# A change to a kernel

A Trainium2 kernel in Tile for eight cores. Each change is traced through the code before it is run; then its result is given, and at the end why.

## The inputs

From the reference program:

~~~python
D_MODEL = 1024
BATCH = 1
SEQ = 1024
DEPTH = 1
N_META = 16
BLOCK = 128
META_PAD = BLOCK - N_META
RET_HEADS = 4
RET_DK = D_MODEL // 8
RET_DV = D_MODEL // 4
DIFF_HEADS = 8
DIFF_HD = D_MODEL // 16
DIFF_VD = 2 * DIFF_HD
CONV_WIDTH = D_MODEL
CONV_K = 3
N_BRANCH = 3
BRANCH_W = D_MODEL
D_FF = 4 * D_MODEL
EPS = 1e-6
NEG_INF = -1e30
IN_WIDTHS = (RET_HEADS * RET_DK, RET_HEADS * RET_DK, RET_HEADS * RET_DV, RET_HEADS * RET_DV,
             2 * DIFF_HEADS * DIFF_HD, 2 * DIFF_HEADS * DIFF_HD, DIFF_HEADS * DIFF_VD,
             CONV_WIDTH, CONV_WIDTH, CONV_WIDTH, N_BRANCH * D_MODEL)
D_IN = sum(IN_WIDTHS)
kernel_name = "hybrid_retention_diffattn_shortconv_block"
_drawn_inputs = setup_float32
def setup_float32(seed: int = 0) -> dict:
    key = jax.random.key(0)
    ks = jax.random.split(key, 13)
    nrm = jax.random.normal
    f32 = jnp.float32
    return {
        "x": nrm(ks[0], (BATCH, SEQ, D_MODEL), f32),
        "meta_tokens": nrm(ks[1], (N_META, D_MODEL), f32),
        "norm1_w": 1.0 + 0.02 * nrm(ks[2], (DEPTH, D_MODEL), f32),
        "w_in": nrm(ks[3], (DEPTH, D_MODEL, D_IN), f32) * D_MODEL ** -0.5,
        "conv_w": nrm(ks[4], (DEPTH, CONV_K, CONV_WIDTH), f32) * CONV_K ** -0.5,
        "diff_lambda": 0.1 * nrm(ks[5], (DEPTH, 4, DIFF_HD), f32),
        "diff_subln_w": 1.0 + 0.02 * nrm(ks[6], (DEPTH, DIFF_VD), f32),
        "w_branch": nrm(ks[7], (DEPTH, N_BRANCH, BRANCH_W, D_MODEL), f32) * BRANCH_W ** -0.5,
        "w_out": nrm(ks[8], (DEPTH, D_MODEL, D_MODEL), f32) * D_MODEL ** -0.5,
        "norm2_w": 1.0 + 0.02 * nrm(ks[9], (DEPTH, D_MODEL), f32),
        "w_up": nrm(ks[10], (DEPTH, D_MODEL, D_FF), f32) * D_MODEL ** -0.5,
        "w_down": nrm(ks[11], (DEPTH, D_FF, D_MODEL), f32) * D_FF ** -0.5,
        "final_norm_w": 1.0 + 0.02 * nrm(ks[12], (D_MODEL,), f32),
    }
def setup_float32(seed=0):
    import zlib
    import numpy as np
    out = dict(_drawn_inputs(seed))
    spreads = {}
    factors = {'diff_subln_w': 7.148, 'norm2_w': 3.545, 'final_norm_w': 2.875}
    for name, (base, spread) in spreads.items():
        noise = np.random.default_rng([zlib.crc32(name.encode()), seed]).standard_normal(out[name].shape)
        drawn = base * np.exp(spread * noise) if base else spread * noise
        out[name] = __import__('jax').numpy.asarray(drawn.astype(out[name].dtype))
    for name, factor in factors.items():
        out[name] = (out[name] * factor).astype(out[name].dtype)
    return out
def setup_inputs():
    return {k: jnp.asarray(v).astype(jnp.bfloat16) for k, v in setup_float32(0).items()}
~~~

## The kernel

This version passes the check below.

~~~python
import contextlib
import numpy as np
import ml_dtypes
import concourse.bass as bass
import concourse.tile as tile
from concourse import mybir
from concourse.libnrt import ArmIdentity, get_dma_mask_from_physical
BF = mybir.dt.bfloat16
F32 = mybir.dt.float32
ACT = mybir.ActivationFunctionType
ALU = mybir.AluOpType
AX = mybir.AxisListType
T = 1040
NM = 16
EPS = 1e-6
NB = 8
GRP = [list(range(8))]
def input_shard_spec():
    return {"conv_w": (None, None, ("core_a", "core_b", "hbm"))}
def _chip_peers():
    arms = [ArmIdentity(k, n=512) for k in range(512)]
    at = {(a.node_id_4, a.logical): a.pa for a in arms}
    return {int(a): [at[a.node_id_4, a.logical - a.logical % 8 + r] for r in range(8)] for a in arms}
def _consts():
    bf = ml_dtypes.bfloat16
    sq = np.zeros((128, 256), np.float32)
    sq[:, 0:128] = np.eye(128)
    q = np.arange(128)
    sq[:, 128:256] = np.where(q[:, None] >= q[None, :], 0.0, -1e30)
    pos = np.arange(T, dtype=np.float64)
    kaug = np.zeros((8, 2, T), np.float64)
    for h in range(8):
        slope = 2.0 ** (-(h + 1))
        kaug[h, 0] = slope * 32 * (pos // 32)
        kaug[h, 1] = slope * (pos % 32)
    ret = np.zeros((8, 128, 260), np.float32)
    i = np.arange(128, dtype=np.float64)
    for c in range(8):
        h = c // 2
        lg = np.log1p(-np.exp2(-5.0 - h))
        d = i[None, :] - i[:, None]
        ks = 128.0 ** -0.5
        ret[c, :, 0:128] = np.where(d >= 0, ks * np.exp(lg * np.maximum(d, 0)), 0.0)
        ret[c, :, 128:256] = np.exp(lg * (i + 1.0))[None, :]
        ret[c, :, 256] = ks * np.exp(lg * (127.0 - i))
        ret[c, :, 257] = np.exp(lg * 128.0)
        ret[c, 0:16, 258] = ks * np.exp(lg * (127.0 - np.arange(112, 128)))
    return sq.astype(bf), kaug.astype(bf), ret
def kernel(tc, ins, outs):
    nc = tc.nc
    out = outs[0]
    x = ins["x"]
    w_in = ins["w_in"]
    sq_np, kaug_np, ret_np = _consts()
    sq_d = nc.inline_tensor(sq_np, name="c_sq")
    kaug_d = nc.inline_tensor(kaug_np, name="c_kaug")
    ret_d = nc.inline_tensor(ret_np, name="c_ret")
    peers = _chip_peers()
    with tc.tile_pool(name="cst", bufs=1) as cst, \
         tc.tile_pool(name="xch", bufs=1) as xch, \
         tc.tile_pool(name="wst2", bufs=1) as wst2, \
         contextlib.ExitStack() as ctx:
        sq = cst.tile([128, 256], BF, name="sq")
        ident = sq[:, 0:128]
        mbias = sq[:, 128:256]
        rows = cst.tile([32, 128], BF, name="rows")
        colw = cst.tile([128, 32], F32, name="colw")
        rsl = cst.tile([128, 4], F32, name="rsl")
        gate = cst.tile([128, 1], BF, name="gate")
        mhalf = cst.tile([128, 1], F32, name="mhalf")
        ones = cst.tile([128, 128], BF, name="ones")
        gin = xch.tile([128, 8, 3, 128], BF, name="gin")
        din = xch.tile([128, 8, 128], BF, name="din")
        cin = xch.tile([128, 8, 128], BF, name="cin")
        rin = xch.tile([128, 8, 2, 128], BF, name="rin")
        qk = xch.tile([128, 2, T], BF, name="qk")
        def big():
            return wst2.tile([128, 8, 1024], BF, name="big", tag="big", bufs=6)
        nc.gpsimd.memset(mhalf[:], -0.5)
        nc.gpsimd.memset(ones[:], 1.0 / 256)
        def rstd_of(pool, ms, p, tag):
            r = pool.tile([128, 1], F32, name=tag, tag=tag, bufs=4)
            nc.gpsimd.tensor_tensor(r[0:p], ms, mhalf[0:p, 0:1], ALU.pow)
            return r
        with tc.tile_pool(name="sB", bufs=1, side="right") as sB, \
             tc.tile_pool(name="ps", bufs=1, space=bass.MemoryType.PSUM) as ps, \
             tc.collective(replica_groups=GRP, shared_outs=[gin[:], din[:], cin[:], rin[:], qk[:]], sems=5) as cc:
            sem_g, sem_d, sem_c, sem_r, sem_x = cc.sems
            poolA = tc.tile_pool(name="sA", bufs=1, side="left")
            s1 = poolA.__enter__()
            def proj_ps():
                return ps.tile([128, 512], F32, name="pj", tag="pj", bufs=2)
            def tr_ps(tag="trp"):
                return ps.tile([128, 1024], BF, name="trp", tag=tag, bufs=2)
            def xtile(name):
                return s1.tile([128, T], BF, name=name, tag="xt", bufs=4)
            def xtileB(name):
                return sB.tile([128, T], BF, name=name, tag="xtb", bufs=4)
            nc.scalar.dma_start(out=sq[:], in_=sq_d[:, :])
            xs = [s1.tile([128, 2, T], BF, name="xs", tag="S", bufs=2) for i in range(2)]
            xt = [xtile("xt")] + [xs[i // 2][:, i % 2, :] for i in range(4)] + [xtileB("xt") for t in range(4)]
            for t in (1, 2, 0, 3, 4):
                src = ins["meta_tokens"][:, :] if t == 0 else x[0, (t - 1) * 128:t * 128, :]
                nc.sync.dma_start(out=xt[t][0:(NM if t == 0 else 128), 0:1024], in_=src)
            nc.scalar.dma_start(out=rows[0:8, :], in_=ins["norm1_w"][0, :].rearrange("(k p) -> k p", p=128))
            nc.gpsimd.dma_start(out=rows[8:16, :], in_=ins["norm2_w"][0, :].rearrange("(k p) -> k p", p=128))
            nc.gpsimd.dma_start(out=rows[16:19, :], in_=ins["conv_w"][0, :, :])
            nc.gpsimd.dma_start(out=rows[19:20, :], in_=ins["diff_subln_w"][:, :])
            pid = nc.sync.partition_id()
            off = pid * 128
            hoff = (pid // 2) * 128
            wv = w_in[0].rearrange("(k p) n -> p k n", p=128)
            def wtile(pool, tag, bufs, *cols):
                w = pool.tile([128, 8, sum(c[2] for c in cols)], BF, name="w", tag=tag, bufs=bufs)
                at = 0
                for o, b, sz in cols:
                    nc.sync.dma_start(out=w[:, :, at:at + sz], in_=wv[:, :, bass.ds(o + b, sz)])
                    at += sz
                return w
            kq = [s1.tile([128, T], BF, name=f"kq{m}") for m in range(2)]
            qq = [s1.tile([128, 1024], BF, name=f"qq{m}") for m in range(2)]
            for m in range(2):
                nc.vector.memset(qq[m][64:66, :], 1.0)
            rc = s1.tile([128, 260], F32, name="rc")
            w_dq = wtile(s1, "A", 2, (off, 3072, 128))
            w_dk = wtile(s1, "A", 2, (off, 4096, 128))
            w_v = wtile(s1, "wv", 1, (off, 1024, 128), (off, 5120, 128))
            for t in range(5, 9):
                nc.sync.dma_start(out=xt[t][:, 0:1024], in_=x[0, (t - 1) * 128:t * 128, :])
            for m in range(2):
                nc.sync.dma_start(out=kq[m][64:66, :], in_=kaug_d[bass.ds(pid, 1), :, :].rearrange("a r t -> (a r) t"))
            lamt = s1.tile([128, 256], BF, name="lamt", tag="AT", bufs=2)
            nc.sync.dma_start(out=lamt[:], in_=ins["diff_lambda"][0].rearrange("a b -> (a b)").partition_broadcast(128))
            w_rx = wtile(sB, "wc", 2, (hoff + (pid % 2) * 512, 0, 128))
            nc.sync.dma_start(out=rc[:], in_=ret_d[bass.ds(pid, 1), :, :].rearrange("a p n -> (a p) n"))
            w_rg = wtile(sB, "wc", 2, (off, 2048, 128))
            wbr = {}
            def load_wbr(b):
                wbr[b] = big()
                nc.sync.dma_start(out=wbr[b][:], in_=ins["w_branch"][0, b].rearrange("(k p) n -> p k n", p=128))
            w_g = [wtile(sB, "xtb", 4, (pid * 384, 9216 + i * 128, 128)) for i in range(3)]
            w_cb = wtile(sB, "xtb", 4, (off, 6144, 128))
            load_wbr(1)
            load_wbr(0)
            w_cc = wtile(sB, "wc", 2, (off, 7168, 128))
            load_wbr(2)
            w_cx = wtile(sB, "wc", 2, (off, 8192, 128))
            wout = big()
            nc.sync.dma_start(out=wout[:], in_=ins["w_out"][0].rearrange("(k p) n -> p k n", p=128))
            wupv = ins["w_up"][0].rearrange("(k p) n -> p k n", p=128)
            wdnv = ins["w_down"][0].rearrange("(k p) n -> p k n", p=128)
            wup = [big(), big()]
            nc.sync.dma_start(out=wup[0][:], in_=wupv[:, :, 0:1024])
            nc.sync.dma_start(out=wup[1][:], in_=wupv[:, :, 1024:2048])
            META, H0, H1 = (0, NM), (NM, 512), (NM + 512, 512)
            def projT(w, chunks, evac, wo=0):
                for (c0, n) in chunks:
                    pt = proj_ps()
                    for k in range(8):
                        nc.tensor.matmul(pt[:, 0:n], lhsT=w[:, k, wo:wo + 128], rhs=hT[:, k, c0:c0 + n],
                                         start=(k == 0), stop=(k == 7))
                    with tc.high_priority():
                        after = evac(pt, c0, n)
                    if after:
                        after()
            def ev_dq(pt, c0, n):
                nc.scalar.mul(qq[0][0:64, c0 - NM:c0 - NM + n], pt[0:64, 0:n], 0.125)
                nc.scalar.mul(qq[1][0:64, c0 - NM:c0 - NM + n], pt[64:128, 0:n], 0.125)
            def ev_dk(pt, c0, n):
                nc.vector.tensor_copy(kq[0][0:64, c0:c0 + n], pt[0:64, 0:n])
                nc.vector.tensor_copy(kq[1][0:64, c0:c0 + n], pt[64:128, 0:n])
            V = s1.tile([128, 9, 256], BF, name="V")
            def projV(t, eng):
                p = NM if t == 0 else 128
                c0 = 0 if t == 0 else NM + (t - 1) * 128
                pt = proj_ps()
                for k in range(8):
                    nc.tensor.matmul(pt[0:p, 0:256], lhsT=hT[:, k, c0:c0 + p], rhs=w_v[:, k, :], start=(k == 0), stop=(k == 7))
                if eng is nc.scalar:
                    nc.scalar.copy(V[0:p, t, :], pt[0:p, 0:256])
                else:
                    nc.vector.tensor_copy(V[0:p, t, :], pt[0:p, 0:256])
            qdT, kd = xtile("qdT"), xtile("kd")
            qT, kT = qk[:, 0, NM:T], qk[:, 1, :]
            intraT = rc[:, 0:128]
            qdec = rc[:, 128:256]
            rx = xtile("rx")
            def ev_rx(pt, c0, n):
                nc.scalar.copy(rx[:, c0:c0 + n], pt[:, 0:n])
            def exchange_qk():
                for arm in tc.SwitchCoreId([mybir.EngineType.Pool], n=512):
                    rank = arm.logical % 8
                    for to in (rank, rank ^ 1):
                        dst, me = peers[int(arm)][to], peers[int(arm)][rank]
                        mask = get_dma_mask_from_physical(me.phys, dst.phys)
                        assert mask.bit_count() == 16
                        cc.remote_dma(qk[:, rank % 2, :], rx[:], remote_sem=sem_x, pid=dst.pnc, routing_id=dst.rid, dma_engine_mask=mask)
                cc.wait_inc(sem_x, 32, acquire=[qk[:]])
            hT = sB.tile([128, 8, T], BF, name="hT")
            n1 = [colw[:, k:k + 1] for k in range(8)]
            cw = [colw[:, 16 + k:17 + k] for k in range(3)]
            sub_w = colw[:, 19:20]
            trb = {}
            def square(t, eng):
                p = NM if t == 0 else 128
                junk = s1.tile([128, T], BF, name="junk", tag="P", bufs=4)
                ss = s1.tile([128, 1], F32, name="ss", tag="ss", bufs=5)
                if eng is nc.scalar:
                    nc.scalar.activation(junk[0:p, 0:1024], xt[t][0:p, 0:1024], ACT.Square, accum_out=ss[0:p])
                else:
                    nc.vector.scalar_tensor_tensor(junk[0:p, 0:1024], xt[t][0:p, 0:1024], 1.0, xt[t][0:p, 0:1024],
                                                   op0=ALU.mult, op1=ALU.mult, accum_out=ss[0:p])
                nc.gpsimd.tensor_scalar(ss[0:p], ss[0:p], 1.0 / 1024, EPS, op0=ALU.mult, op1=ALU.add)
                nc.gpsimd.tensor_tensor(ss[0:p], ss[0:p], mhalf[0:p, 0:1], ALU.pow)
                return ss
            def scale(t, rs):
                p = NM if t == 0 else 128
                nc.vector.tensor_scalar_mul(xt[t][0:p, 0:1024], xt[t][0:p, 0:1024], rs[0:p])
            def trans(t):
                i = (t - 1) % 4
                if i == 0:
                    for q in range(4):
                        trb[q] = tr_ps("trp" if q < 2 else "sp")
                for k in range(8):
                    o = (k % 2) * 512 + i * 128
                    nc.tensor.transpose(trb[k // 2][:, o:o + 128], xt[t][:, k * 128:(k + 1) * 128], ident)
            def trans_evac(c0, on_act):
                for k in (0, 2, 1, 3, 4, 6, 5, 7):
                    src = trb[k // 2][:, (k % 2) * 512:(k % 2) * 512 + 512]
                    if k // 2 in on_act:
                        nc.scalar.activation(hT[:, k, c0:c0 + 512], src, ACT.Copy, scale=n1[k])
                    else:
                        nc.vector.tensor_scalar_mul(hT[:, k, c0:c0 + 512], src, n1[k])
            with tc.manual_schedule(engines={mybir.EngineType.PE, mybir.EngineType.Activation, mybir.EngineType.DVE, mybir.EngineType.Pool}):
                warm = ps.tile([128, 512], F32, name="ov", tag="ov", bufs=2)
                for i in range(40):
                    nc.tensor.matmul(warm[:, 0:128], lhsT=ones[:], rhs=ones[:], start=True, stop=True)
                cps = proj_ps()
                nc.tensor.matmul(cps[:, 0:8], lhsT=rows[0:8, :], rhs=ident[0:8, 0:8], start=True, stop=True)
                r1 = square(1, nc.scalar)
                r2 = square(2, nc.vector)
                nc.vector.tensor_copy(colw[:, 0:8], cps[:, 0:8])
                r3 = square(3, nc.scalar)
                scale(1, r1)
                trans(1)
                scale(2, r2)
                trans(2)
                r4 = square(4, nc.scalar)
                scale(3, r3)
                trans(3)
                r0 = square(0, nc.scalar)
                scale(4, r4)
                trans(4)
                scale(0, r0)
                trans_evac(NM, (1, 3))
                projT(w_dq, [H0], ev_dq)
                r5 = square(5, nc.scalar)
                mps = tr_ps("ov")
                for k in range(8):
                    nc.tensor.transpose(mps[:, k * 128:k * 128 + NM], xt[0][0:NM, k * 128:(k + 1) * 128], ident[0:NM, 0:NM])
                nc.vector.tensor_mul(hT[:, :, 0:NM], mps[:].rearrange("p (k c) -> p k c", k=8)[:, :, 0:NM],
                                     colw[:, 0:8].unsqueeze(2).to_broadcast([128, 8, NM]))
                r6 = square(6, nc.scalar)
                projT(w_dk, [H0, META], ev_dk)
                r7 = square(7, nc.scalar)
                projV(1, nc.vector)
                scale(5, r5)
                projV(2, nc.vector)
                r8 = square(8, nc.vector)
                trans(5)
                projV(3, nc.scalar)
                scale(6, r6)
                trans(6)
                projV(4, nc.scalar)
                scale(7, r7)
                trans(7)
                projV(0, nc.scalar)
                scale(8, r8)
                trans(8)
                trans_evac(NM + 512, (1, 3))
            projT(w_dq, [H1], ev_dq)
            projT(w_dk, [H1], ev_dk)
            for t in range(5, 9):
                projV(t, nc.scalar)
            cps = tr_ps()
            nc.tensor.transpose(cps[:, 0:20], rows[0:20, :], ident[0:20, 0:20])
            nc.vector.tensor_copy(colw[:, 8:19], cps[:, 8:19])
            nc.vector.tensor_scalar_mul(colw[:, 19:20], cps[:, 19:20], 0.8)
            lamp = s1.tile([128, 2, 64], F32, name="lamp", tag="A", bufs=2)
            lams = s1.tile([128, 4], F32, name="lams")
            lt = lamt[:].rearrange("p (a b c) -> p a b c", a=2, b=2)
            nc.vector.tensor_mul(lamp[:], lt[:, :, 0, :], lt[:, :, 1, :])
            nc.vector.reduce_sum(lams[:, 0:2], lamp[:], axis=AX.X)
            nc.scalar.activation(lams[:, 0:2], lams[:, 0:2], ACT.Exp)
            nc.vector.tensor_sub(lams[:, 2:3], lams[:, 1:2], lams[:, 0:1])
            nc.vector.tensor_scalar_add(lams[:, 2:3], lams[:, 2:3], -0.2)
            nlam = lams[:, 2:3]
            dsend = s1.tile([128, 8, 128], BF, name="dsend", tag="xt", bufs=4)
            bnds = [0, 400, 912, 1040]
            def attn_gen(b):
                n = NM + 128 * (b + 1)
                P = []
                s1t = []
                for m in range(2):
                    S = s1.tile([128, T], F32, name="S", tag="S", bufs=2)
                    mx = s1.tile([128, 4], F32, name="mx", tag="mx", bufs=4)
                    nch = 0
                    for ci in range(3):
                        lo, hi = bnds[ci], min(bnds[ci + 1], n)
                        if lo >= n:
                            break
                        nch += 1
                        sp = ps.tile([128, 512], F32, name="sp", tag="sp", bufs=2)
                        last = hi == n
                        nc.tensor.matmul(sp[:, 0:hi - lo], lhsT=qq[m][0:66, b * 128:(b + 1) * 128], rhs=kq[m][0:66, lo:hi],
                                         start=True, stop=not last)
                        if last:
                            nc.tensor.matmul(sp[:, n - 128 - lo:n - lo], lhsT=ident, rhs=mbias, start=False, stop=True)
                        nc.vector.tensor_scalar(S[:, lo:hi], sp[:, 0:hi - lo], 1.0, -3.0e38, op0=ALU.mult, op1=ALU.max,
                                                accum_out=mx[:, ci:ci + 1])
                    nmx = s1.tile([128, 1], F32, name="nmx", tag="nmx", bufs=4)
                    nc.vector.tensor_reduce(nmx[:], mx[:, 0:nch], axis=AX.X, op=ALU.max, negate=True)
                    Pm = s1.tile([128, T], BF, name="P", tag="P", bufs=4)
                    sm = s1.tile([128, 1], F32, name="sm", tag="sm", bufs=6)
                    nc.scalar.activation(Pm[:, 0:n], S[:, 0:n], ACT.Exp, bias=nmx[:], accum_out=sm[:])
                    P.append(Pm)
                    s1t.append(sm)
                cf = s1.tile([128, 4], F32, name="cf", tag="cf", bufs=3)
                nc.vector.reciprocal(cf[:, 0:1], s1t[1][:])
                nc.vector.scalar_tensor_tensor(cf[:, 1:2], s1t[0][:], nlam, cf[:, 0:1], op0=ALU.mult, op1=ALU.mult)
                A = s1.tile([128, T], BF, name="A", tag="A", bufs=2)
                nc.vector.scalar_tensor_tensor(A[:, 0:n], P[1][:, 0:n], cf[:, 1:2], P[0][:, 0:n], op0=ALU.mult, op1=ALU.add)
                yield
                AT = s1.tile([128, 9, 128], BF, name="AT", tag="AT", bufs=2)
                pt = tr_ps()
                for kb in range(b + 1):
                    nc.tensor.transpose(pt[:, kb * 128:(kb + 1) * 128], A[:, NM + kb * 128:NM + (kb + 1) * 128], ident)
                ptm = tr_ps()
                nc.tensor.transpose(ptm[0:NM, 0:128], A[:, 0:NM], ident)
                nc.any.tensor_copy(AT[:, 0:b + 1, :].rearrange("p a c -> p (a c)"), pt[:, 0:(b + 1) * 128])
                nc.any.tensor_copy(AT[0:NM, 8, :], ptm[0:NM, 0:128])
                yield
                ov = ps.tile([128, 512], F32, name="ov", tag="ov", bufs=2)
                nc.tensor.matmul(ov[:, 0:128], lhsT=AT[0:NM, 8, :], rhs=V[0:NM, 0, 128:256], start=True, stop=False)
                for kb in range(b + 1):
                    nc.tensor.matmul(ov[:, 0:128], lhsT=AT[:, kb, :], rhs=V[:, kb + 1, 128:256], start=False, stop=kb == b)
                oj = s1.tile([128, 128], BF, name="oj", tag="oj", bufs=1)
                nc.scalar.activation(oj[:], ov[:, 0:128], ACT.Square, accum_out=cf[:, 2:3])
                nc.gpsimd.tensor_scalar(cf[:, 3:4], s1t[0][:], s1t[0][:], EPS, op0=ALU.mult, op1=ALU.mult)
                nc.gpsimd.tensor_scalar(cf[:, 2:3], cf[:, 2:3], 1.0 / 128, cf[:, 3:4], op0=ALU.mult, op1=ALU.add)
                rs = rstd_of(s1, cf[:, 2:3], 128, "rsd")
                on = s1.tile([128, 128], BF, name="on", tag="on", bufs=2)
                nc.scalar.activation(on[:], ov[:, 0:128], ACT.Copy, scale=rs[:])
                yield
                po = tr_ps()
                nc.tensor.transpose(po[:, 0:128], on[:], ident)
                nc.scalar.activation(dsend[:, b, :], po[:, 0:128], ACT.Copy, scale=sub_w)
            def attn_block(b):
                for _ in attn_gen(b):
                    pass
            rsend = s1.tile([128, 8, 2, 128], BF, name="rsend", tag="wv", bufs=1)
            state = [None]
            def kdec(t0, t1):
                pk = tr_ps()
                for t in range(t0, t1):
                    p = NM if t == 0 else 128
                    c0 = 0 if t == 0 else NM + (t - 1) * 128
                    nc.tensor.transpose(pk[0:p, (t - t0) * 128:(t - t0 + 1) * 128], kT[:, c0:c0 + p], ident)
                f0 = t0
                if t0 == 0:
                    nc.vector.tensor_scalar_mul(kd[0:NM, 0:128], pk[0:NM, 0:128], rc[0:NM, 258:259])
                    f0 = 1
                nc.vector.tensor_scalar_mul(kd[:, f0 * 128:t1 * 128], pk[:, (f0 - t0) * 128:(t1 - t0) * 128], rc[:, 256:257])
            def ret_chunk(c):
                pkv = NM if c == 0 else 128
                kv = ps.tile([128, 512], F32, name="ov", tag="ov", bufs=2)
                nc.tensor.matmul(kv[:, 0:128], lhsT=kd[0:pkv, c * 128:(c + 1) * 128], rhs=V[0:pkv, c, 0:128], start=True, stop=True)
                stn = s1.tile([128, 128], F32, name="st", tag="st", bufs=2)
                if c == 0:
                    nc.vector.tensor_copy(stn[:], kv[:, 0:128])
                else:
                    nc.vector.scalar_tensor_tensor(stn[:], state[0][:], rc[:, 257:258], kv[:, 0:128], op0=ALU.mult, op1=ALU.add)
                state[0] = stn
                sb = s1.tile([128, 128], BF, name="sb", tag="sb", bufs=2)
                nc.gpsimd.tensor_copy(sb[:], stn[:])
                sc = ps.tile([128, 512], F32, name="ov", tag="ov", bufs=2)
                nc.tensor.matmul(sc[:, 0:128], lhsT=kT[:, NM + c * 128:NM + (c + 1) * 128], rhs=qT[:, c * 128:(c + 1) * 128],
                                 start=True, stop=True)
                scm = s1.tile([128, 128], BF, name="scm", tag="scm", bufs=2)
                nc.vector.tensor_mul(scm[:], sc[:, 0:128], intraT)
                yp = ps.tile([128, 512], F32, name="ov", tag="ov", bufs=2)
                nc.tensor.matmul(yp[:, 0:128], lhsT=V[:, c + 1, 0:128], rhs=scm[:], start=True, stop=False)
                nc.tensor.matmul(yp[:, 0:128], lhsT=sb[:], rhs=qdT[:, c * 128:(c + 1) * 128], start=False, stop=True)
                nc.any.tensor_copy(rsend[:, c, 0, :], yp[:, 0:128])
            projT(w_rx, [META, H0, H1], ev_rx)
            exchange_qk()
            for b in range(2):
                attn_block(b)
            for h in range(2):
                nc.vector.tensor_mul(qdT[:, h * 512:(h + 1) * 512].rearrange("p (c i) -> p c i", i=128),
                                     qT[:, h * 512:(h + 1) * 512].rearrange("p (c i) -> p c i", i=128),
                                     qdec.unsqueeze(1).to_broadcast([128, 4, 128]))
            kdec(0, 8)
            attn_block(2)
            for c in range(0, 3):
                ret_chunk(c)
            def ev_rg(pt, c0, n):
                b0 = (c0 - NM) // 128
                th = sB.tile([128, 512], F32, name="th", tag="th", bufs=2)
                nc.scalar.activation(th[:, 0:n], pt[:, 0:n], ACT.Tanh, scale=0.5)
                nc.vector.scalar_tensor_tensor(rsend[:, b0:b0 + 4, 1, :], th[:, 0:n].rearrange("p (s f) -> p s f", s=4), 1.0,
                                               pt[:, 0:n].rearrange("p (s f) -> p s f", s=4), op0=ALU.add, op1=ALU.mult)
            projT(w_rg, [H0, H1], ev_rg)
            attn_block(3)
            for c in range(3, 6):
                ret_chunk(c)
            attn_block(4)
            for c in range(6, 8):
                ret_chunk(c)
            cc.remote_dma_broadcast_einops(rin[:].rearrange("p s a f -> p s (a f)"), rsend[:].rearrange("p s a f -> p s (a f)"),
                                           remote_sem=sem_r, rearrange="R p S f -> S p R f")
            attn_block(5)
            a6, a7 = attn_gen(6), attn_gen(7)
            next(a6)
            next(a7)
            cbs = xtile("cbs")
            def ev_cb(pt, c0, n):
                nc.scalar.copy(cbs[:, c0 - NM:c0 - NM + n], pt[:, 0:n])
            projT(w_cb, [H0, H1], ev_cb)
            u = xtileB("u")
            def ev_cc(pt, c0, n):
                nc.scalar.copy(u[:, c0:c0 + n], pt[:, 0:n])
            projT(w_cc, [META, H0, H1], ev_cc)
            def ev_cx(pt, c0, n):
                nc.vector.tensor_mul(u[:, c0:c0 + n], pt[:, 0:n], u[:, c0:c0 + n])
                if c0 < NM:
                    return
                def chain():
                    o = slice(c0 - NM, c0 - NM + n)
                    yv = sB.tile([128, 512], BF, name="th", tag="th", bufs=2)
                    nc.vector.tensor_scalar_mul(yv[:], u[:, c0 - 2:c0 - 2 + n], cw[0])
                    nc.vector.scalar_tensor_tensor(yv[:], u[:, c0 - 1:c0 - 1 + n], cw[1], yv[:], op0=ALU.mult, op1=ALU.add)
                    nc.vector.scalar_tensor_tensor(yv[:], u[:, c0:c0 + n], cw[2], yv[:], op0=ALU.mult, op1=ALU.add)
                    nc.vector.tensor_mul(cbs[:, o], cbs[:, o], yv[:])
                return chain
            gsend = sB.tile([128, 8, 3, 128], BF, name="gsend")
            def gate_evac(gi):
                def ev_g(pt, c0, n):
                    th = sB.tile([128, 512], F32, name="th", tag="th", bufs=2)
                    nc.scalar.activation(th[:, 0:n], pt[:, 0:n], ACT.Tanh, scale=0.5)
                    b0 = (c0 - NM) // 128
                    nc.vector.tensor_scalar(gsend[:, b0:b0 + 4, gi, :], th[:].rearrange("p (s f) -> p s f", s=4), 0.5, 0.5,
                                            op0=ALU.mult, op1=ALU.add)
                return ev_g
            projT(w_g[0], [H0, H1], gate_evac(0))
            projT(w_cx, [META, H0, H1], ev_cx)
            with tc.manual_schedule(engines={mybir.EngineType.PE}):
                next(a6)
                next(a6)
                projT(w_g[1], [H0], gate_evac(1))
                next(a6, None)
                cc.wait_inc(sem_r, 16, acquire=[rin[:]])
                yc = qk[:, 0, 0:1024].rearrange("p (a f) -> p a f", a=8)
                ysq = qk[:, 1, 0:1024].rearrange("p (a f) -> p a f", a=8)
                rv = rin[:].rearrange("p (h e) a f -> p e a h f", e=2)
                ycv = yc.rearrange("p (h e) f -> p e h f", e=2)
                yqv = ysq.rearrange("p (h e) f -> p e h f", e=2)
                def v4(t):
                    return t[:].rearrange("p (h f) -> p h f", h=4)
                pm = ps.tile([128, 512], F32, name="pj", tag="pj", bufs=2)
                for e in range(2):
                    i_pm = nc.tensor.matmul(pm[:], lhsT=ones[:], rhs=rv[:, e, 0], start=(e == 0), stop=(e == 1))
                for e in range(2):
                    nc.vector.tensor_sub(ycv[:, e], rv[:, e, 0], v4(pm))
                    nc.scalar.activation(yqv[:, e], ycv[:, e], ACT.Square)
                next(a7)
                projT(w_g[1], [H1], gate_evac(1))
                pv = ps.tile([128, 512], F32, name="pj", tag="pj", bufs=2)
                for h in range(4):
                    for e in range(2):
                        i_pv = nc.tensor.matmul(pv[:, h:h + 1], lhsT=ysq[:, 2 * h + e, :], rhs=ones[:, 0:1], start=(e == 0), stop=(e == 1))
                projT(w_g[2], [H0], gate_evac(2))
                next(a7)
                nc.vector.tensor_scalar(rsl[:, 0:4], pv[:, 0:4], EPS, None, op0=ALU.add)
                nc.gpsimd.tensor_tensor(rsl[:, 0:4], rsl[:, 0:4], mhalf[:].to_broadcast([128, 4]), ALU.pow)
                dg = sB.tile([128, 4, 128], BF, name="th", tag="th", bufs=2)
                for h in range(4):
                    nc.vector.tensor_scalar_mul(dg[:, h, :], ident, rsl[:, h:h + 1])
                rb = ps.tile([128, 512], F32, name="pj", tag="pj", bufs=2)
                nc.tensor.matmul(rb[:], lhsT=ones[:], rhs=dg[:].rearrange("p h f -> p (h f)"), start=True, stop=True)
                for e in range(2):
                    nc.vector.scalar_tensor_tensor(ycv[:, e], ycv[:, e], 128.0, v4(rb), op0=ALU.mult, op1=ALU.mult)
                    nc.vector.tensor_mul(rv[:, e, 0], ycv[:, e], rv[:, e, 1])
                projT(w_g[2], [H1], gate_evac(2))
                next(a7, None)
            csend = cbs[:, 0:1024].rearrange("p (s f) -> p s f", s=8)
            cc.remote_dma_broadcast_einops(cin[:], csend, remote_sem=sem_c, rearrange="R p S f -> S p R f")
            cc.remote_dma_broadcast_einops(din[:], dsend[:], remote_sem=sem_d, rearrange="R p S f -> S p R f")
            cc.remote_dma_broadcast_einops(gin[:].rearrange("p s a f -> p s (a f)"), gsend[:].rearrange("p s a f -> p s (a f)"),
                                           remote_sem=sem_g, rearrange="R p S f -> S p R f")
            nc.gpsimd.tensor_copy(gate[:], gsend[:, 7, 2, 127:128])
            poolA.__exit__(None, None, None)
            s2w = ctx.enter_context(tc.tile_pool(name="s2w", bufs=1, side="left", reuse_waits="tile"))
            late = [s2w.tile([128, 8, 1024], BF, name=f"late{i}") for i in range(3)]
            wup += late[0:2]
            for i in range(3):
                nc.gpsimd.tensor_copy(late[i][:, 0, 0:1], gate[:])
            cc.wait_inc(sem_c, 16, acquire=[cin[:]])
            cc.wait_inc(sem_g, 16, acquire=[gin[:]])
            cc.wait_inc(sem_d, 16, acquire=[din[:]])
        with tc.tile_pool(name="s2", bufs=1, side="right", reuse_waits="tile") as s2, \
             tc.tile_pool(name="ps2", bufs=1, space=bass.MemoryType.PSUM, reuse_waits="tile") as ps2:
            SP_ORDER = tc.manual_schedule(engines={mybir.EngineType.SP})
            SP_ORDER.__enter__()
            xr = s2.tile([128, 1024], BF, name="xr")
            fnw = s2.tile([128, 1024], BF, name="fnw")
            for t in (xr, fnw):
                nc.gpsimd.tensor_copy(t[:, 0:1], gate[:])
            nc.sync.dma_start(out=xr[:], in_=x[0, bass.ds(off, 128), :])
            nc.sync.dma_start(out=fnw[:], in_=ins["final_norm_w"][:].partition_broadcast(128))
            nc.sync.dma_start(out=late[0][:], in_=wupv[:, :, 2048:3072])
            nc.sync.dma_start(out=late[1][:], in_=wupv[:, :, 3072:4096])
            nc.sync.dma_start(out=late[2][:], in_=wdnv[:, 0:8, :])
            wdn = late[2:]
            for i in range(1, 4):
                w = big()
                nc.sync.dma_start(out=w[:], in_=wdnv[:, i * 8:(i + 1) * 8, :])
                wdn.append(w)
            SP_ORDER.__exit__(None, None, None)
            def pb():
                return ps2.tile([128, 512], F32, name="pb", tag="pb", bufs=4)
            ginf = gin[:].rearrange("p s a f -> p (s a f)")
            acc = s2.tile([128, 1024], F32, name="acc")
            mT = s2.tile([128, 8, 128], BF, name="mT")
            mTf = mT[:].rearrange("p k f -> p (k f)")
            def branch(bi, b, act):
                for jh in range(2):
                    pt = pb()
                    for jj in range(4):
                        j = jh * 4 + jj
                        for k in range(8):
                            nc.tensor.matmul(pt[:, jj * 128:(jj + 1) * 128], lhsT=wbr[b][:, k, j * 128:(j + 1) * 128],
                                             rhs=act[:, k, :], start=(k == 0), stop=(k == 7))
                    sl = slice(jh * 512, (jh + 1) * 512)
                    g = ginf[:, b * 1024 + jh * 512:b * 1024 + (jh + 1) * 512]
                    if bi == 0:
                        nc.vector.tensor_mul(acc[:, sl], pt[:], g)
                    else:
                        tm = s2.tile([128, 512], F32, name="tm", tag="tm", bufs=2)
                        nc.vector.tensor_mul(tm[:], pt[:], g)
                        nc.vector.tensor_add((mTf if bi == 2 else acc)[:, sl], tm[:], acc[:, sl])
            branch(0, 2, cin)
            branch(1, 0, rin[:, :, 0])
            branch(2, 1, din)
            x1 = s2.tile([128, 1024], F32, name="x1")
            h2 = s2.tile([128, 1024], BF, name="h2", tag="h2")
            h2T = s2.tile([128, 8, 128], BF, name="h2T")
            sst = s2.tile([128, 12], F32, name="sst")
            jk = s2.tile([128, 512], BF, name="jk", tag="jk", bufs=2)
            for j in range(2):
                sl = slice(j * 512, (j + 1) * 512)
                pt = pb()
                for k in range(8):
                    nc.tensor.matmul(pt[:], lhsT=mT[:, k, :], rhs=wout[:, k, sl], start=(k == 0), stop=(k == 7))
                nc.vector.tensor_add(h2[:, sl], pt[:], xr[:, sl])
                nc.vector.tensor_add(x1[:, sl], pt[:], xr[:, sl])
                pt2 = ps2.tile([128, 1024], BF, name="pt2", tag="pt2", bufs=1)
                for k in range(4):
                    nc.tensor.transpose(pt2[:, k * 128:(k + 1) * 128], h2[:, j * 512 + k * 128:j * 512 + (k + 1) * 128], ident)
                for k in range(4):
                    kk = j * 4 + k
                    if k % 2 == 0:
                        nc.vector.tensor_scalar_mul(h2T[:, kk, :], pt2[:, k * 128:(k + 1) * 128], colw[:, 8 + kk:9 + kk])
                    else:
                        nc.scalar.activation(h2T[:, kk, :], pt2[:, k * 128:(k + 1) * 128], ACT.Copy, scale=colw[:, 8 + kk:9 + kk])
            for j in range(2):
                nc.scalar.activation(jk[:], x1[:, j * 512:(j + 1) * 512], ACT.Square, accum_out=sst[:, j:j + 1])
            nc.vector.tensor_add(sst[:, 2:3], sst[:, 0:1], sst[:, 1:2])
            nc.vector.tensor_scalar(sst[:, 2:3], sst[:, 2:3], 1.0 / 1024, EPS, op0=ALU.mult, op1=ALU.add)
            nc.vector.reciprocal(sst[:, 3:4], sst[:, 2:3])
            uT = s2.tile([128, 32, 128], BF, name="uT")
            for f4 in range(8):
                pt = pb()
                for fi in range(4):
                    f = f4 * 4 + fi
                    for k in range(8):
                        nc.tensor.matmul(pt[:, fi * 128:(fi + 1) * 128], lhsT=wup[f // 8][:, k, (f % 8) * 128:(f % 8 + 1) * 128],
                                         rhs=h2T[:, k, :], start=(k == 0), stop=(k == 7))
                rl = s2.tile([128, 512], F32, name="rl", tag="rl", bufs=2)
                nc.scalar.activation(rl[:], pt[:], ACT.Relu)
                nc.vector.tensor_mul(uT[:, f4 * 4:(f4 + 1) * 4, :].rearrange("p a c -> p (a c)"), rl[:], rl[:])
            x2 = s2.tile([128, 1024], F32, name="x2")
            parts = [(0, 512), (512, 256), (768, 256)]
            pd = [ps2.tile([128, 512], F32, name=f"pd{i}") for i in range(3)]
            def down(pi, f):
                c0, n = parts[pi]
                nc.tensor.matmul(pd[pi][:, 0:n], lhsT=uT[:, f, :], rhs=wdn[f // 8][:, f % 8, c0:c0 + n], start=(f == 0), stop=(f == 31))
            for f in range(24):
                for pi in range(3):
                    down(pi, f)
            for pi, (c0, n) in enumerate(parts):
                for f in range(24, 32):
                    down(pi, f)
                nc.vector.scalar_tensor_tensor(x2[:, c0:c0 + n], pd[pi][:, 0:n], sst[:, 3:4], x1[:, c0:c0 + n], op0=ALU.mult, op1=ALU.add)
                jk = s2.tile([128, 512], BF, name="jk", tag="jk", bufs=2)
                nc.scalar.activation(jk[:, 0:n], x2[:, c0:c0 + n], ACT.Square, accum_out=sst[:, 4 + pi:5 + pi])
            nc.vector.tensor_scalar(sst[:, 7:8], sst[:, 4:5], sst[:, 5:6], EPS * 1024, op0=ALU.add, op1=ALU.add)
            nc.vector.tensor_scalar(sst[:, 8:9], sst[:, 7:8], sst[:, 6:7], 1.0 / 1024, op0=ALU.add, op1=ALU.mult)
            rs3 = rstd_of(s2, sst[:, 8:9], 128, "rs3")
            fo = s2.tile([128, 4, 256], BF, name="fo")
            ev = wst2.tile([128, 4, 8, 256], BF, name="ev", tag="big", bufs=6)
            outv = out[0].rearrange("(r p) (c f) -> p c r f", p=128, c=4)
            for c in range(4):
                nc.vector.scalar_tensor_tensor(fo[:, c, :], x2[:, c * 256:(c + 1) * 256], rs3[:], fnw[:, c * 256:(c + 1) * 256],
                                               op0=ALU.mult, op1=ALU.mult)
            with tc.collective(replica_groups=GRP, shared_outs=[ev[:]], sems=4) as c2:
                for arm in tc.SwitchCoreId([mybir.EngineType.Pool], n=512):
                    rank = arm.logical % 8
                    dst = peers[int(arm)][0]
                    masks = [get_dma_mask_from_physical(p.phys, dst.phys) for p in peers[int(arm)]]
                    for c in range(4 if rank else 0):
                        c2.remote_dma(ev[:, c, rank, :], fo[:, c, :], remote_sem=c2.sems[c], pid=dst.pnc, routing_id=dst.rid,
                                      dma_engine_mask=masks[rank])
                    if rank == 0:
                        c2.wait_entry_barrier(synchronizes=[ev[:]])
                        for c in range(4):
                            c2.wait_inc(c2.sems[c], sum(m.bit_count() for m in masks[1:]), acquire=[ev[:, c]])
            with tc.If(pid == 0):
                nc.sync.dma_start(out=out[0, 0:128, :], in_=fo[:].rearrange("p c f -> p (c f)"))
                for c in range(4):
                    nc.sync.dma_start(out=outv[:, c, 1:8], in_=ev[:, c, 1:8])
~~~

## The check

Each version is built for the chip and then run in the instruction-level simulator with its race detector on. The run must end, and the outputs must be finite and agree with the reference within bounds. A version can fail by a data race, a semaphore race, a deadlock, NaN or inf, wrong values, a read of memory that it has not written, or a refusal by the build. The simulator fills memory that was never written with NaN and refuses most reads of bytes that still belong to an earlier tile. Tile gives a tile its slot at its first write; tiles of one tag take their slots in the order in which the code first writes them, while other ready work may be reordered; a deadlock over slots is found when the kernel is built.

## Change 1, to the kernel above

~~~diff
--- before.py
+++ after.py
@@ -530,7 +530,7 @@
             def pb():
                 return ps2.tile([128, 512], F32, name="pb", tag="pb", bufs=4)
             ginf = gin[:].rearrange("p s a f -> p (s a f)")
-            acc = s2.tile([128, 1024], F32, name="acc")
+            acc = s2.tile([128, 1024], F32, name="acc", tag="acc", bufs=1)
             mT = s2.tile([128, 8, 128], BF, name="mT")
             mTf = mT[:].rearrange("p k f -> p (k f)")
             def branch(bi, b, act):
@@ -557,41 +557,69 @@
             h2T = s2.tile([128, 8, 128], BF, name="h2T")
             sst = s2.tile([128, 12], F32, name="sst")
             jk = s2.tile([128, 512], BF, name="jk", tag="jk", bufs=2)
+            po = [ps2.tile([128, 512], F32, name="pd", tag=f"pd{j}", bufs=1) for j in range(2)]
+            th2 = [ps2.tile([128, 4, 128], BF, name="th2", tag=t, bufs=1) for t in ("pt2", "pd2")]
+            def out_mm(j, ks):
+                for k in ks:
+                    nc.tensor.matmul(po[j][:], lhsT=mT[:, k, :], rhs=wout[:, k, j * 512:(j + 1) * 512], start=(k == 0), stop=(k == 7))
+            def h2_piece(q):
+                j = q // 2
+                sl = slice(q * 256, (q + 1) * 256)
+                nc.vector.tensor_add(h2[:, sl], po[j][:, (q % 2) * 256:(q % 2 + 1) * 256], xr[:, sl])
+                tp = th2[q % 2][:, j * 2:j * 2 + 2, :]
+                for k in range(2):
+                    nc.tensor.transpose(tp[:, k, :], h2[:, (q * 2 + k) * 128:(q * 2 + k + 1) * 128], ident)
+                if q % 2:
+                    nc.vector.tensor_mul(h2T[:, q * 2:q * 2 + 2, :], tp, colw[:, 8 + q * 2:10 + q * 2].unsqueeze(2).to_broadcast([128, 2, 128]))
+                else:
+                    for k in range(2):
+                        kk = q * 2 + k
+                        nc.scalar.activation(h2T[:, kk, :], tp[:, k, :], ACT.Copy, scale=colw[:, 8 + kk:9 + kk])
+            uT = s2.tile([128, 32, 128], BF, name="uT")
+            up_ps = [None] * 8
+            def up_mm(f4, ks):
+                if up_ps[f4] is None:
+                    up_ps[f4] = pb()
+                pt = up_ps[f4]
+                for k in ks:
+                    for fi in range(4):
+                        f = f4 * 4 + fi
+                        nc.tensor.matmul(pt[:, fi * 128:(fi + 1) * 128], lhsT=wup[f // 8][:, k, (f % 8) * 128:(f % 8 + 1) * 128],
+                                         rhs=h2T[:, k, :], start=(k == 0 and fi == 0), stop=(k == 7 and fi == 3))
+            def up_act(f4):
+                rl = s2.tile([128, 512], F32, name="rl", tag="rl", bufs=2)
+                nc.scalar.activation(rl[:], up_ps[f4][:], ACT.Relu)
+                nc.vector.tensor_mul(uT[:, f4 * 4:(f4 + 1) * 4, :].rearrange("p a c -> p (a c)"), rl[:], rl[:])
+            out_mm(0, range(4))
+            out_mm(1, range(2))
+            out_mm(0, range(4, 8))
+            h2_piece(0)
+            out_mm(1, range(2, 8))
+            h2_piece(1)
+            for f4 in range(4):
+                up_mm(f4, range(0, 2))
+            h2_piece(2)
+            for f4 in range(4):
+                up_mm(f4, range(2, 4))
+            h2_piece(3)
             for j in range(2):
                 sl = slice(j * 512, (j + 1) * 512)
-                pt = pb()
-                for k in range(8):
-                    nc.tensor.matmul(pt[:], lhsT=mT[:, k, :], rhs=wout[:, k, sl], start=(k == 0), stop=(k == 7))
-                nc.vector.tensor_add(h2[:, sl], pt[:], xr[:, sl])
-                nc.vector.tensor_add(x1[:, sl], pt[:], xr[:, sl])
-                pt2 = ps2.tile([128, 1024], BF, name="pt2", tag="pt2", bufs=1)
-                for k in range(4):
-                    nc.tensor.transpose(pt2[:, k * 128:(k + 1) * 128], h2[:, j * 512 + k * 128:j * 512 + (k + 1) * 128], ident)
-                for k in range(4):
-                    kk = j * 4 + k
-                    if k % 2 == 0:
-                        nc.vector.tensor_scalar_mul(h2T[:, kk, :], pt2[:, k * 128:(k + 1) * 128], colw[:, 8 + kk:9 + kk])
-                    else:
-                        nc.scalar.activation(h2T[:, kk, :], pt2[:, k * 128:(k + 1) * 128], ACT.Copy, scale=colw[:, 8 + kk:9 + kk])
+                nc.vector.tensor_add(x1[:, sl], po[j][:], xr[:, sl])
             for j in range(2):
                 nc.scalar.activation(jk[:], x1[:, j * 512:(j + 1) * 512], ACT.Square, accum_out=sst[:, j:j + 1])
             nc.vector.tensor_add(sst[:, 2:3], sst[:, 0:1], sst[:, 1:2])
             nc.vector.tensor_scalar(sst[:, 2:3], sst[:, 2:3], 1.0 / 1024, EPS, op0=ALU.mult, op1=ALU.add)
             nc.vector.reciprocal(sst[:, 3:4], sst[:, 2:3])
-            uT = s2.tile([128, 32, 128], BF, name="uT")
-            for f4 in range(8):
-                pt = pb()
-                for fi in range(4):
-                    f = f4 * 4 + fi
-                    for k in range(8):
-                        nc.tensor.matmul(pt[:, fi * 128:(fi + 1) * 128], lhsT=wup[f // 8][:, k, (f % 8) * 128:(f % 8 + 1) * 128],
-                                         rhs=h2T[:, k, :], start=(k == 0), stop=(k == 7))
-                rl = s2.tile([128, 512], F32, name="rl", tag="rl", bufs=2)
-                nc.scalar.activation(rl[:], pt[:], ACT.Relu)
-                nc.vector.tensor_mul(uT[:, f4 * 4:(f4 + 1) * 4, :].rearrange("p a c -> p (a c)"), rl[:], rl[:])
+            for f4 in range(4):
+                up_mm(f4, range(4, 8))
+                up_act(f4)
+            for f4 in range(4, 8):
+                up_mm(f4, range(8))
+                up_act(f4)
             x2 = s2.tile([128, 1024], F32, name="x2")
-            parts = [(0, 512), (512, 256), (768, 256)]
-            pd = [ps2.tile([128, 512], F32, name=f"pd{i}") for i in range(3)]
+            xf = s2.tile([128, 1024], F32, name="xf", tag="acc", bufs=1)
+            parts = [(0, 512), (512, 384), (896, 128)]
+            pd = [ps2.tile([128, 512], F32, name="pd", tag=f"pd{i}", bufs=1) for i in range(3)]
             def down(pi, f):
                 c0, n = parts[pi]
                 nc.tensor.matmul(pd[pi][:, 0:n], lhsT=uT[:, f, :], rhs=wdn[f // 8][:, f % 8, c0:c0 + n], start=(f == 0), stop=(f == 31))
@@ -604,15 +632,20 @@
                 nc.vector.scalar_tensor_tensor(x2[:, c0:c0 + n], pd[pi][:, 0:n], sst[:, 3:4], x1[:, c0:c0 + n], op0=ALU.mult, op1=ALU.add)
                 jk = s2.tile([128, 512], BF, name="jk", tag="jk", bufs=2)
                 nc.scalar.activation(jk[:, 0:n], x2[:, c0:c0 + n], ACT.Square, accum_out=sst[:, 4 + pi:5 + pi])
-            nc.vector.tensor_scalar(sst[:, 7:8], sst[:, 4:5], sst[:, 5:6], EPS * 1024, op0=ALU.add, op1=ALU.add)
-            nc.vector.tensor_scalar(sst[:, 8:9], sst[:, 7:8], sst[:, 6:7], 1.0 / 1024, op0=ALU.add, op1=ALU.mult)
-            rs3 = rstd_of(s2, sst[:, 8:9], 128, "rs3")
+                nc.vector.scalar_tensor_tensor(xf[:, c0:c0 + n], x2[:, c0:c0 + n], 32.0, fnw[:, c0:c0 + n], op0=ALU.mult, op1=ALU.mult)
+                if pi == 1:
+                    rs3 = sst[:, 8:9]
+            nc.gpsimd.tensor_scalar(rs3, sst[:, 6:7], sst[:, 7:8], None, op0=ALU.add)
+            nc.gpsimd.tensor_tensor(rs3, rs3, mhalf[:, 0:1], ALU.pow)
             fo = s2.tile([128, 4, 256], BF, name="fo")
             ev = wst2.tile([128, 4, 8, 256], BF, name="ev", tag="big", bufs=6)
             outv = out[0].rearrange("(r p) (c f) -> p c r f", p=128, c=4)
             for c in range(4):
-                nc.vector.scalar_tensor_tensor(fo[:, c, :], x2[:, c * 256:(c + 1) * 256], rs3[:], fnw[:, c * 256:(c + 1) * 256],
-                                               op0=ALU.mult, op1=ALU.mult)
+                sl = slice(c * 256, (c + 1) * 256)
+                if c % 2:
+                    nc.scalar.activation(fo[:, c, :], xf[:, sl], ACT.Copy, scale=rs3)
+                else:
+                    nc.vector.tensor_scalar_mul(fo[:, c, :], xf[:, sl], rs3)
             with tc.collective(replica_groups=GRP, shared_outs=[ev[:]], sems=4) as c2:
                 for arm in tc.SwitchCoreId([mybir.EngineType.Pool], n=512):
                     rank = arm.logical % 8
~~~

### Trace

1. The diff, in order.
 - `acc` gains `tag="acc", bufs=1`.
 - The out-projection moves from `pb()` tiles to `po[0..1]`, under PSUM tags `pd0` and `pd1`. The transposes move to `th2[0..1]`, under tags `pt2` and `pd2`, each `[128, 4, 128]` BF.
 - `out_mm`, `h2_piece`, `up_mm` and `up_act` are new. `h2T` fills in four pieces, and the up-projection runs k in parts over `pb` banks with one start per bank.
 - The `x1` adds move after the four pieces and read `po[j]`.
 - `xf` `[128, 1024]` F32 is new under tag `acc`. `parts` becomes 512/384/128, and `pd` takes tags `pd0..pd2`.
 - In the tail, the two DVE `tensor_scalar` lines writing `sst[:, 7:8]` and `sst[:, 8:9]` go, and so does `rstd_of`. New are a write of `xf` per part, `rs3 = sst[:, 8:9]`, and two Pool operations.
 - `fo` is now `xf` times `rs3`, on ACT for odd `c` and on DVE for even `c`.

2. PSUM banks of `ps2`. `pb` takes 4 and `pt2`, `pd0`, `pd1`, `pd2` take one each, so 8 of 8. A `th2` tile is 4·128·2 = 1024 bytes, below the 2 KiB bank. The total fits exactly.

3. Do the shared tags `pd0..pd2` close a cycle? `po[0]` is first written by `out_mm(0, range(4))`, and its last reader is the `x1` add for j=0. `pd[0]` is first written by `down(0, 0)`, which follows those adds in code. `th2[1]` (tag `pd2`) is last read by the `tensor_mul` in `h2_piece(3)`, and `pd[2]` comes later. The earlier tile never needs the later one: the `x1` add reads `po` and `xr` only. No cycle.

4. `out_mm` order: bank j=0 gets k 0..3, bank j=1 gets k 0..1, bank j=0 gets k 4..7, then bank j=1 gets k 2..7. Each bank has one start, at k=0, and the groups lie in separate banks, so neither start clears the other's bits. `h2_piece(0)` is emitted after k=7 of `po[0]`, and `h2_piece(1)` reads the other half of the same bank. `h2_piece(2)` comes after k=7 of `po[1]`. `mT` is complete from `branch(2, 1, din)`.

5. `h2_piece` by hand.
 - q=0: j=0, columns 0:256, `po[0][:, 0:256]`, `th2[0][:, 0:2]`. ACT writes kk 0 and 1 with colw 8 and 9.
 - q=1: columns 256:512, `th2[1][:, 0:2]`, colw 10:12, h2T 2:4.
 - q=2: j=1, columns 512:768, `th2[0][:, 2:4]`, kk 4 and 5, colw 12 and 13.
 - q=3: `th2[1][:, 2:4]`, colw 14:16, h2T 6:8.
 The weights match k. The second transpose into a bank clears bits, but nothing accumulates there and the data stays. Each pair of 2-byte elements is an aligned word, since runs are 128 elements long and start on a multiple of 256 bytes. PE writes next to ACT or DVE reads of one `th2` bank lie within one tile, which Tile serialises by bank.

6. Operand rules in these pieces. The DVE add has one PSUM input (`po`) and one SBUF input (`xr`). The `tensor_mul` has `tp` in PSUM and `colw` in SBUF, broadcast over 128. The Trainium skill's "PSUM — Partial Sum Buffer" allows a VectorE instruction at most one PSUM tensor input, and both keep to that. The outputs are in SBUF, so the narrow-write rule does not apply.

7. `up_mm` start flags. In a `pb` bank the start stands only at k=0, fi=0. It clears the bank's bits over all four quadrants. Then k=0, fi=1 writes columns 128:256 without start: the bits are clear there, so it overwrites. fi=2 and fi=3 do the same. k=1, fi=0 finds its bit set and adds. This is the idiom the same page gives, first flag only on the first matmul in the bank with disjoint columns. Could another group clear it midway? f4=0..3 hold four separate `pb` slots, each with one start, so no.

8. Order of k. `range(0, 2)` for f4 0..3 needs h2T 0 and 1 from q=0. `range(2, 4)` needs q=1, emitted earlier. `range(4, 8)` needs q=2 and q=3, also earlier. f4=4 takes the slot freed by `up_act(0)`, whose ReLU comes right after k=7 of f4=0. At f4=7, f=28..31 uses `wup[3]`, columns 512:1024. The indices hold, and the slots cycle without a wait on later work.

9. `stop` stands only at k=7, fi=3. The Trainium skill, on that PSUM page, measures `last_mm` as having no observable effect, and the ReLU reads after all 32 matmuls of the bank.

10. SBUF. `xf` shares the slot of `acc`, whose last read is the add into `mTf` in the third `branch`. The first write of `xf` follows `down`, far later and after `acc` is released. `uT` only moves. No growth to sum.

11. `down` parts: 512+384+128 = 1024 and each is at most one bank. The sums of squares land in `sst[:, 4:5]`, `sst[:, 5:6]` and `sst[:, 6:7]` for pi 0, 1, 2. `xf` is x2·32·fnw over the same columns, so all of `xf` is written.

12. Tail: who writes each column of `sst`? Columns 0 and 1 come from the two squares. Columns 2 and 3 come from `tensor_add`, `tensor_scalar` and `reciprocal`. Columns 4..6 are in step 11. The new read is `nc.gpsimd.tensor_scalar(rs3, sst[:, 6:7], sst[:, 7:8], None, op0=ALU.add)`, with column 7 as the per-partition scalar. The deleted line `nc.vector.tensor_scalar(sst[:, 7:8], sst[:, 4:5], sst[:, 5:6], EPS * 1024, ...)` was its only writer. Does the `if pi == 1:` body replace it? That body is just `rs3 = sst[:, 8:9]`, a Python binding that emits no instruction. Nor does any accumulator output reach 7: `sst[:, 4 + pi:5 + pi]` ends at 6:7. Columns 4 and 5 are now written and never read.

13. Scale check on the intended arithmetic: (sum + 1024·EPS)^-0.5 times 32 is the reciprocal RMS, so the 32.0 is consistent. The missing part is exactly the sum of columns 4 and 5 plus the epsilon, which column 7 should carry.

14. What do the bytes of column 7 hold? `sst` is a tile of `s2`, opened on the right side after `sB` closed there. By declared sizes, about 18 KiB of `s2` precedes it (`xr` 2048, `fnw` 2048, `acc` 4096, `mT` 2048, `x1` 4096, `h2` 2048, `h2T` 2048). `sB` spans more than that with `hT` (16640 bytes), four `xtb` slots and two `wc` slots. If the pools stack in order, the bytes still belong to an earlier `sB` tile, and the read is refused. The exact placement is not printed; were the bytes untouched, they would be never-written memory. Either way `sst` itself never wrote them.

15. The rest. `rs3` as the ACT `scale` and as the DVE scalar is a legal `[128, 1]` F32 operand. The Pool operations touch only SBUF. The final `fo` writes cover c=0..3 before the collective reads them.

16. Weighing. The PSUM regrouping and slot sharing close in steps 2 to 9. The read of `sst[:, 7:8]` is certain on every schedule and every core, and it is the first fault met. The forecast is a refused read of unwritten or foreign bytes; NaN reaching `fo` is the alternative label if the simulator let the read through.

Verdict before the run: it reads memory that it has not written, or goes out of bounds (chance of passing: 2 in 100).

### Result

The version read memory that it had not written, or went out of bounds.

~~~text
concourse.bass_interp.WorkerFailure: Worker process crashed during simulation: 1 (exit code 1), 2 (exit code 1), 3 (exit code 1), 4 (exit code 1), 5 (exit code 1), 6 (exit code 1), 7 (exit code 1), 8 (exit code 1)
Worker 1 raised RuntimeError: Attempt to read data for sbuf tensor sst_2701 (id: 258) accessed memory that's potentially conflicting with
- hT_203 (line 199, id: 52)
(The other workers' errors are in this exception's `raised`, and on stderr.)
~~~

## Trying a fix

Step 12 found it: column 7 of `sst` is read without a writer. The message's `sst_2701` is that tile, and `hT_203` is the `sB` tile whose old bytes lie there, as step 14 expected. The `if pi == 1:` body must supply the deleted sum.

~~~diff
--- before.py
+++ after.py
@@ -635,4 +635,5 @@
                 nc.vector.scalar_tensor_tensor(xf[:, c0:c0 + n], x2[:, c0:c0 + n], 32.0, fnw[:, c0:c0 + n], op0=ALU.mult, op1=ALU.mult)
                 if pi == 1:
+                    nc.vector.tensor_scalar(sst[:, 7:8], sst[:, 4:5], sst[:, 5:6], EPS * 1024, op0=ALU.add, op1=ALU.add)
                     rs3 = sst[:, 8:9]
             nc.gpsimd.tensor_scalar(rs3, sst[:, 6:7], sst[:, 7:8], None, op0=ALU.add)
~~~

At `pi == 1` the squares for columns 4 and 5 are already emitted, so column 7 receives both sums plus 1024·EPS, and Pool adds column 6 before the power. With the factor 32.0 this is the reciprocal RMS. No tile or bank is added. The remaining risk is a fault hidden in the regrouped up-projection or the shared PSUM slots, which the trace found sound. Chance of passing: 91 in 100.

The patched version passed the check.

The run confirms that column 7 of `sst` was the missing write, and no second fault showed behind it; it was not run on a chip. The patch cures the fault: both squared sums and the epsilon reach `rs3` again. It gives up nothing of the change and adds only an operation that the new tail depends on. The pass covers the PSUM regrouping and the slot sharing only as parts of the whole version, since no run tested them alone.

## Why change 1 failed

The rule comes from the check: most reads of bytes that still belong to an earlier tile are refused, this one among them, and a tile's slot does not bring its columns with it written. Before the change, the deleted DVE line wrote column 7 ahead of its reader.

A chip would be harmed too. By the code, the final norm would take old bytes in place of two of its three partial sums and the epsilon. Not run on a chip.

The trace in hindsight. Step 12 decided it: it lists the writers of each `sst` column and sees that the `if pi == 1:` body emits nothing. Step 14 miscounts what precedes `sst`: its listed tiles do give 18432 bytes, but the list omits the two `tm` slots that `branch` takes before `sst`, 2048 bytes each, so the sum is 22528 bytes. Its conclusion stands, since `hT`, four `xtb` slots and two `wc` slots together exceed that too. It left the placement open, and the message settles that doubt. The patched version leaves the PSUM regrouping, the shared `pd` tags and the `acc`/`xf` slot untouched and passes in the simulator, in line with steps 2 to 10; that settles nothing about a chip.

To carry over. When a change splits a reduction over scratch columns and deletes the old combining lines, list for every column read afterwards the instruction that writes it, and do not count as a writer a conditional body that only binds a name.
